# Attention tail of the even layer: MoBA head pairing and value product, unit scheduling, and filler shares

A Trainium2 kernel in Tile, reviewed for correctness before it was run.

## The reference

~~~python
import math
import jax, jax.numpy as jnp
from jax import lax
import numpy as np
D_MODEL = 1024
BATCH = 1
SEQ = 256
DEPTH = 2
HEAD_DIM = 64
N_HEADS_DIFF = 8
N_HEADS_MOBA = 8
DIFF_HALF = HEAD_DIM // 2
MOBA_BLOCK = 256
MOBA_TOPK = 3
MOBA_Q_CHUNK = 64
ATTN_Q_BLOCK = 128
GMLP_CHUNK = 128
GMLP_GROUPS = 8
GMLP_WIDTH = 512
CONV_CH = 512
CONV_KERNEL = 31
D_FF = -(-8 * D_MODEL // (3 * 256)) * 256
ROPE_THETA = 10000.0
EPS = 1e-6
N_EVEN = (DEPTH + 1) // 2
N_ODD = DEPTH // 2
EVEN_IN = 3 * N_HEADS_DIFF * HEAD_DIM + 3 * N_HEADS_MOBA * HEAD_DIM
EVEN_OUT = (N_HEADS_DIFF + N_HEADS_MOBA) * HEAD_DIM
ODD_IN = 2 * GMLP_WIDTH + 2 * CONV_CH
ODD_OUT = GMLP_WIDTH + CONV_CH
kernel_name = "hybrid_diffattn_moba_gmlp_conformer_block"
def rms_norm(x, g):
    xf = x.astype(jnp.float32)
    y = xf * lax.rsqrt(jnp.mean(xf * xf, axis=-1, keepdims=True) + EPS)
    return (y * g.astype(jnp.float32)).astype(x.dtype)
def layer_norm(x, g, b):
    xf = x.astype(jnp.float32)
    mu = jnp.mean(xf, axis=-1, keepdims=True)
    xc = xf - mu
    y = xc * lax.rsqrt(jnp.mean(xc * xc, axis=-1, keepdims=True) + EPS)
    return (y * g.astype(jnp.float32) + b.astype(jnp.float32)).astype(x.dtype)
def rope_tables(dim):
    inv = 1.0 / (ROPE_THETA ** (jnp.arange(0, dim, 2, dtype=jnp.float32) / dim))
    ang = jnp.arange(SEQ, dtype=jnp.float32)[:, None] * inv[None, :]
    return jnp.cos(ang), jnp.sin(ang)
def apply_rope(x, cos, sin):
    x1, x2 = jnp.split(x, 2, axis=-1)
    c = cos.astype(x.dtype)
    s = sin.astype(x.dtype)
    return jnp.concatenate([x1 * c - x2 * s, x2 * c + x1 * s], axis=-1)
def diff_attention(q, k, v, lam):
    B, H = q.shape[0], q.shape[1]
    nq = SEQ // ATTN_Q_BLOCK
    scale = DIFF_HALF ** -0.5
    qb = jnp.moveaxis(q.reshape(B, H, 2, nq, ATTN_Q_BLOCK, DIFF_HALF), 3, 0)
    kpos = jnp.arange(SEQ)
    def block(args):
        q_blk, i = args
        s = jnp.einsum('bhmqd,bhmkd->bhmqk', q_blk, k).astype(jnp.float32) * scale
        qpos = i * ATTN_Q_BLOCK + jnp.arange(ATTN_Q_BLOCK)
        s = jnp.where(kpos[None, :] <= qpos[:, None], s, -jnp.inf)
        p = jax.nn.softmax(s, axis=-1)
        w = p[:, :, 0] - lam * p[:, :, 1]
        return jnp.einsum('bhqk,bhkd->bhqd', w.astype(v.dtype), v)
    out = lax.map(block, (qb, jnp.arange(nq)))
    return jnp.moveaxis(out, 0, 2).reshape(B, H, SEQ, HEAD_DIM)
def moba_attention(q, k, v):
    B, H, S, D = q.shape
    nb = -(-S // MOBA_BLOCK)
    pad = nb * MOBA_BLOCK - S
    kp = jnp.pad(k, ((0, 0), (0, 0), (0, pad), (0, 0)))
    vp = jnp.pad(v, ((0, 0), (0, 0), (0, pad), (0, 0)))
    kb = kp.reshape(B, H, nb, MOBA_BLOCK, D)
    vb = vp.reshape(B, H, nb, MOBA_BLOCK, D)
    kbar = jnp.mean(kb.astype(jnp.float32), axis=3)
    qblk = jnp.arange(S) // MOBA_BLOCK
    gate = jnp.einsum('bhsd,bhnd->bhsn', q.astype(jnp.float32), kbar)
    past = jnp.arange(nb)[None, :] < qblk[:, None]
    gate = jnp.where(past, gate, -jnp.inf)
    kk = min(MOBA_TOPK, nb)
    _, idx = lax.top_k(gate, kk)
    nc = S // MOBA_Q_CHUNK
    qc = jnp.moveaxis(q.reshape(B, H, nc, MOBA_Q_CHUNK, D), 2, 0)
    ic = jnp.moveaxis(idx.reshape(B, H, nc, MOBA_Q_CHUNK, kk), 2, 0)
    bi = jnp.arange(B)[:, None, None, None]
    hi = jnp.arange(H)[None, :, None, None]
    scale = D ** -0.5
    offs = jnp.arange(MOBA_BLOCK)
    def chunk(args):
        q_c, idx_c, c = args
        q0 = c * MOBA_Q_CHUNK
        j = q0 // MOBA_BLOCK
        k_sel = kb[bi, hi, idx_c]
        v_sel = vb[bi, hi, idx_c]
        s_sel = jnp.einsum('bhqd,bhqnkd->bhqnk', q_c, k_sel).astype(jnp.float32) * scale
        valid = jnp.arange(kk) < j
        s_sel = jnp.where(valid[None, None, None, :, None], s_sel, -jnp.inf)
        k_own = lax.dynamic_slice_in_dim(kp, j * MOBA_BLOCK, MOBA_BLOCK, axis=2)
        v_own = lax.dynamic_slice_in_dim(vp, j * MOBA_BLOCK, MOBA_BLOCK, axis=2)
        s_own = jnp.einsum('bhqd,bhkd->bhqk', q_c, k_own).astype(jnp.float32) * scale
        qpos = q0 + jnp.arange(MOBA_Q_CHUNK)
        kpos = j * MOBA_BLOCK + offs
        s_own = jnp.where(kpos[None, :] <= qpos[:, None], s_own, -jnp.inf)
        s_all = jnp.concatenate([s_sel.reshape(B, H, MOBA_Q_CHUNK, kk * MOBA_BLOCK), s_own], axis=-1)
        p = jax.nn.softmax(s_all, axis=-1).astype(v.dtype)
        p_sel = p[..., :kk * MOBA_BLOCK].reshape(B, H, MOBA_Q_CHUNK, kk, MOBA_BLOCK)
        p_own = p[..., kk * MOBA_BLOCK:]
        return (jnp.einsum('bhqnk,bhqnkd->bhqd', p_sel, v_sel)
                + jnp.einsum('bhqk,bhkd->bhqd', p_own, v_own))
    out = lax.map(chunk, (qc, ic, jnp.arange(nc)))
    return jnp.moveaxis(out, 0, 2).reshape(B, H, S, D)
def even_mixer(h, w_in, w_out, qn_g, kn_g, lq1, lk1, lq2, lk2, subln_g, mqn_g, mkn_g, lambda_init):
    B, S, _ = h.shape
    nd = N_HEADS_DIFF * HEAD_DIM
    nm = N_HEADS_MOBA * HEAD_DIM
    proj = h @ w_in
    dq, dk, dv, mq, mk, mv = jnp.split(proj, [nd, 2 * nd, 3 * nd, 3 * nd + nm, 3 * nd + 2 * nm], axis=-1)
    cos32, sin32 = rope_tables(DIFF_HALF)
    dq = dq.reshape(B, S, N_HEADS_DIFF, 2, DIFF_HALF).transpose(0, 2, 3, 1, 4)
    dk = dk.reshape(B, S, N_HEADS_DIFF, 2, DIFF_HALF).transpose(0, 2, 3, 1, 4)
    dq = apply_rope(rms_norm(dq, qn_g), cos32, sin32)
    dk = apply_rope(rms_norm(dk, kn_g), cos32, sin32)
    dv = dv.reshape(B, S, N_HEADS_DIFF, HEAD_DIM).transpose(0, 2, 1, 3)
    f32 = jnp.float32
    lam = (jnp.exp(jnp.sum(lq1.astype(f32) * lk1.astype(f32)))
           - jnp.exp(jnp.sum(lq2.astype(f32) * lk2.astype(f32))) + lambda_init)
    a = diff_attention(dq, dk, dv, lam)
    a = rms_norm(a, subln_g) * (1.0 - lambda_init)
    cos64, sin64 = rope_tables(HEAD_DIM)
    mq = mq.reshape(B, S, N_HEADS_MOBA, HEAD_DIM).transpose(0, 2, 1, 3)
    mk = mk.reshape(B, S, N_HEADS_MOBA, HEAD_DIM).transpose(0, 2, 1, 3)
    mv = mv.reshape(B, S, N_HEADS_MOBA, HEAD_DIM).transpose(0, 2, 1, 3)
    mq = apply_rope(rms_norm(mq, mqn_g), cos64, sin64)
    mk = apply_rope(rms_norm(mk, mkn_g), cos64, sin64)
    m = moba_attention(mq, mk, mv)
    out = jnp.concatenate([a, m], axis=1)
    out = out.transpose(0, 2, 1, 3).reshape(B, S, EVEN_OUT)
    return out @ w_out
def odd_mixer(h, w_in, b_in, w_out, ln_g, ln_b, w_s, b_s, conv_w, conv_b, cln_g, cln_b):
    B, S, _ = h.shape
    proj = h @ w_in + b_in
    gz, ca, cg = jnp.split(proj, [2 * GMLP_WIDTH, 2 * GMLP_WIDTH + CONV_CH], axis=-1)
    gu, gv = jnp.split(jax.nn.gelu(gz), 2, axis=-1)
    gv = layer_norm(gv, ln_g, ln_b)
    nc = S // GMLP_CHUNK
    gvc = gv.reshape(B, nc, GMLP_CHUNK, GMLP_GROUPS, GMLP_WIDTH // GMLP_GROUPS)
    tri = jnp.tril(jnp.ones((GMLP_CHUNK, GMLP_CHUNK), dtype=bool))
    wm = jnp.where(tri[None], w_s, jnp.zeros_like(w_s))
    sg = jnp.einsum('gts,bcsgd->bctgd', wm, gvc) + b_s.T[None, None, :, :, None]
    c_out = gu * sg.reshape(B, S, GMLP_WIDTH)
    c = ca * jax.nn.sigmoid(cg)
    c = lax.conv_general_dilated(c, conv_w[:, None, :], window_strides=(1,),
                                 padding=[(CONV_KERNEL - 1, 0)],
                                 dimension_numbers=('NWC', 'WIO', 'NWC'),
                                 feature_group_count=CONV_CH) + conv_b
    d_out = jax.nn.silu(layer_norm(c, cln_g, cln_b))
    return jnp.concatenate([c_out, d_out], axis=-1) @ w_out
def swiglu(h, w_in, w_out):
    g, u = jnp.split(h @ w_in, 2, axis=-1)
    return (jax.nn.silu(g) * u) @ w_out
def setup_inputs(seed: int = 0) -> dict:
    key = jax.random.key(seed)
    ks = jax.random.split(key, 32)
    def nrm(k, shape, scale):
        return jax.random.normal(k, shape, jnp.float32) * scale
    return {
        "x": nrm(ks[0], (BATCH, SEQ, D_MODEL), 1.0),
        "attn_norm_g": 1.0 + nrm(ks[1], (DEPTH, D_MODEL), 0.02),
        "ffn_norm_g": 1.0 + nrm(ks[2], (DEPTH, D_MODEL), 0.02),
        "ffn_w_in": nrm(ks[3], (DEPTH, D_MODEL, 2 * D_FF), D_MODEL ** -0.5),
        "ffn_w_out": nrm(ks[4], (DEPTH, D_FF, D_MODEL), D_FF ** -0.5),
        "even_w_in": nrm(ks[5], (N_EVEN, D_MODEL, EVEN_IN), D_MODEL ** -0.5),
        "even_w_out": nrm(ks[6], (N_EVEN, EVEN_OUT, D_MODEL), EVEN_OUT ** -0.5),
        "diff_q_norm_g": 1.0 + nrm(ks[7], (N_EVEN, DIFF_HALF), 0.02),
        "diff_k_norm_g": 1.0 + nrm(ks[8], (N_EVEN, DIFF_HALF), 0.02),
        "diff_lambda_q1": nrm(ks[9], (N_EVEN, DIFF_HALF), 0.1),
        "diff_lambda_k1": nrm(ks[10], (N_EVEN, DIFF_HALF), 0.1),
        "diff_lambda_q2": nrm(ks[11], (N_EVEN, DIFF_HALF), 0.1),
        "diff_lambda_k2": nrm(ks[12], (N_EVEN, DIFF_HALF), 0.1),
        "diff_subln_g": 1.0 + nrm(ks[13], (N_EVEN, HEAD_DIM), 0.02),
        "moba_q_norm_g": 1.0 + nrm(ks[14], (N_EVEN, HEAD_DIM), 0.02),
        "moba_k_norm_g": 1.0 + nrm(ks[15], (N_EVEN, HEAD_DIM), 0.02),
        "odd_w_in": nrm(ks[16], (N_ODD, D_MODEL, ODD_IN), D_MODEL ** -0.5),
        "odd_b_in": nrm(ks[17], (N_ODD, ODD_IN), 0.02),
        "odd_w_out": nrm(ks[18], (N_ODD, ODD_OUT, D_MODEL), ODD_OUT ** -0.5),
        "gmlp_ln_g": 1.0 + nrm(ks[19], (N_ODD, GMLP_WIDTH), 0.02),
        "gmlp_ln_b": nrm(ks[20], (N_ODD, GMLP_WIDTH), 0.02),
        "gmlp_w_s": nrm(ks[21], (N_ODD, GMLP_GROUPS, GMLP_CHUNK, GMLP_CHUNK), GMLP_CHUNK ** -0.5),
        "gmlp_b_s": 1.0 + nrm(ks[22], (N_ODD, GMLP_GROUPS, GMLP_CHUNK), 0.02),
        "conv_w": nrm(ks[23], (N_ODD, CONV_KERNEL, CONV_CH), CONV_KERNEL ** -0.5),
        "conv_b": nrm(ks[24], (N_ODD, CONV_CH), 0.02),
        "conv_ln_g": 1.0 + nrm(ks[25], (N_ODD, CONV_CH), 0.02),
        "conv_ln_b": nrm(ks[26], (N_ODD, CONV_CH), 0.02),
    }
def reference(x, attn_norm_g, ffn_norm_g, ffn_w_in, ffn_w_out, even_w_in, even_w_out,
              diff_q_norm_g, diff_k_norm_g, diff_lambda_q1, diff_lambda_k1,
              diff_lambda_q2, diff_lambda_k2, diff_subln_g, moba_q_norm_g, moba_k_norm_g,
              odd_w_in, odd_b_in, odd_w_out, gmlp_ln_g, gmlp_ln_b, gmlp_w_s, gmlp_b_s,
              conv_w, conv_b, conv_ln_g, conv_ln_b):
    for i in range(DEPTH):
        h = rms_norm(x, attn_norm_g[i])
        if i % 2 == 0:
            e = i // 2
            lambda_init = 0.8 - 0.6 * math.exp(-0.3 * i)
            mix = even_mixer(h, even_w_in[e], even_w_out[e], diff_q_norm_g[e], diff_k_norm_g[e],
                             diff_lambda_q1[e], diff_lambda_k1[e], diff_lambda_q2[e], diff_lambda_k2[e],
                             diff_subln_g[e], moba_q_norm_g[e], moba_k_norm_g[e], lambda_init)
        else:
            o = i // 2
            mix = odd_mixer(h, odd_w_in[o], odd_b_in[o], odd_w_out[o], gmlp_ln_g[o], gmlp_ln_b[o],
                            gmlp_w_s[o], gmlp_b_s[o], conv_w[o], conv_b[o], conv_ln_g[o], conv_ln_b[o])
        x = x + mix
        x = x + swiglu(rms_norm(x, ffn_norm_g[i]), ffn_w_in[i], ffn_w_out[i])
    return x
_first_inputs = setup_inputs
def setup_inputs(seed=0):
    import zlib
    import numpy as np
    out = dict(_first_inputs(seed))
    spreads = {}
    factors = {'ffn_norm_g': 3.028,
     'diff_q_norm_g': 4.672,
     'diff_k_norm_g': 4.283,
     'diff_lambda_q2': 8.0,
     'diff_subln_g': 4.683,
     'moba_q_norm_g': 8.0,
     'moba_k_norm_g': 8.0,
     'odd_b_in': 4.587,
     'gmlp_ln_g': 8.0,
     'gmlp_ln_b': 8.0,
     'gmlp_b_s': 8.0,
     'conv_b': 4.279,
     'conv_ln_g': 7.603,
     'conv_ln_b': 8.0}
    for name, (base, spread) in spreads.items():
        noise = np.random.default_rng([zlib.crc32(name.encode()), seed]).standard_normal(out[name].shape)
        drawn = base * np.exp(spread * noise) if base else spread * noise
        out[name] = __import__('jax').numpy.asarray(drawn.astype(out[name].dtype))
    for name, factor in factors.items():
        out[name] = (out[name] * factor).astype(out[name].dtype)
    return out
_narrow_inputs = setup_inputs
def setup_inputs(seed=0):
    out = dict(_narrow_inputs(seed))
    wider = {'gmlp_ln_g': 10.03,
     'gmlp_ln_b': 9.6,
     'gmlp_b_s': 6.78,
     'conv_ln_g': 6.52,
     'conv_ln_b': 6.65}
    for name, times in wider.items():
        mean = out[name].mean()
        out[name] = (mean + times * (out[name] - mean)).astype(out[name].dtype)
    return out
_drawn_inputs = setup_inputs
def setup_inputs(seed=0):
    import zlib
    import numpy as np
    out = dict(_drawn_inputs(seed))
    spreads = {}
    factors = {}
    for name, (base, spread) in spreads.items():
        noise = np.random.default_rng([zlib.crc32(name.encode()), seed]).standard_normal(out[name].shape)
        drawn = base * np.exp(spread * noise) if base else spread * noise
        out[name] = __import__('jax').numpy.asarray(drawn.astype(out[name].dtype))
    for name, factor in factors.items():
        out[name] = (out[name] * factor).astype(out[name].dtype)
    return out
~~~

## The kernel before

This version passed the check below.

Parts that the change does not touch are left out, as marked.

~~~python
import math
from collections import deque
from contextlib import ExitStack
import numpy as np
import concourse.bass as bass
import concourse.tile as tile
from concourse import mybir
from concourse.masks import make_identity
from concourse._compat import with_exitstack
F32 = mybir.dt.float32
FR = mybir.dt.float32r
AF = mybir.ActivationFunctionType
ALU = mybir.AluOpType
AX = mybir.AxisListType
P = 128
S = 256
D = 1024
KT = D // P
MT = S // P
FF = 2816
FT = FF // P
NH = 8
EPS = 1e-6
NEG = -3.0e38
TAPS = 31
WRAW = 3
LOOK = 2
PACE = (3, 1, 2, 1)
WARM = (5, 4)
PUMPS = (0, 9, 7)
SCALE_FROM, T_FROM = 1, 2
SCALE_AT = 4
T_AT = 3
LAG = 2
AHEAD = 10
SHARES = (5, 4, 4, 5, 4, 1, 7, 5, 1, 1, 5, 4, 0, 1, 5, 0, 3, 2, 2, 7, 2)
SPLITS = ((2, 3, 7), (12, 4, 0), (7, 3, 5))
N_T0 = (5, 4, 5)
N_T1 = (10, 5, 10)
TAP_RATE = 0.55
N_DIAG = 12
SOME = (3, 4, 1, 2, 1)
LAMBDA_INIT = 0.8 - 0.6 * math.exp(-0.3 * 0)
@with_exitstack
def trunk_kernel(ctx: ExitStack, tc: tile.TileContext, a: dict, out: bass.AP):
    nc = tc.nc
    consts = ctx.enter_context(tc.tile_pool(name="consts", bufs=1))
    wraw = ctx.enter_context(tc.tile_pool(name="wraw", bufs=WRAW))
    wsplit = ctx.enter_context(tc.tile_pool(name="wsplit", bufs=8))
    act = ctx.enter_context(tc.tile_pool(name="act", bufs=1))
    small = ctx.enter_context(tc.tile_pool(name="small", bufs=3))
    pmm = ctx.enter_context(tc.tile_pool(name="pmm", bufs=4, space=bass.MemoryType.PSUM))
    def mm_bank():
        return pmm.tile([P, 512], F32, name="mm")
    def scratch():
        return act.tile([P, 512], F32, name="scr", tag="scr", bufs=6)
    xs = act.tile([P, MT, D], F32, name="xs")
# ... lines 58 to 61 left out
    class Block:
        def __init__(self, src, rows_, cols, axis, lo_engine):
            self.src, self.rows, self.cols, self.axis = src, rows_, cols, axis
            self.lo_engine = [lo_engine or nc.vector] * 2
            self.per = rows_ // 2
            self.parts, self.left = [None, None], [1, 1]
            self.index, self.loaded, self.pair = len(plan), False, None
        def load(self, pieces=1):
            if self.loaded:
                return
            self.loaded = True
            self.raw = wraw.tile([P, 2048], F32, name="raw").rearrange("p (a b) -> p a b", a=self.rows)
            for i in range(pieces):
                rs = slice(i * self.rows // pieces, (i + 1) * self.rows // pieces)
                nc.sync.dma_start(self.raw[:, rs, :], self.src[:, rs, :])
        def half(self, f):
            if self.parts[f] is None:
                n = self.rows * self.cols // 2
                hr = self.per if self.axis == "k" else self.rows
                self.parts[f] = tuple(wsplit.tile([P, 1024], FR, name=name)[:, :n].rearrange("p (a b) -> p a b", a=hr)
                                      for name in ("whi", "wlo"))
            return self.parts[f]
        def source(self, f):
# ... lines 85 to 87 left out
            return self.raw[:, :, f * c:(f + 1) * c]
        def split_hi(self, f, r=slice(None)):
            nc.scalar.activation(self.half(f)[0][:, r], self.source(f)[:, r], AF.Copy)
        def split_lo(self, f, r=slice(None)):
            hi, lo = self.half(f)
            self.lo_engine[f].tensor_tensor(lo[:, r], self.source(f)[:, r], hi[:, r].bitcast(F32), op=ALU.subtract)
        def split_row(self, i, lo_engine):
            f, r = i // self.per, slice(i % self.per, i % self.per + 1)
            self.split_hi(f, r)
            self.lo_engine[f] = lo_engine
# ... lines 98 to 111 left out
        def at(self, i, cols=None):
            f, r = (i // self.per, i % self.per) if self.axis == "k" else (cols, i)
            while at_block[0] < self.index:
                at_block[0] += 1
# ... lines 116 to 120 left out
    def pump(n):
        for _ in range(min(n, len(todo))):
            b, f, step = todo.popleft()
            step(f)
# ... lines 125 to 128 left out
    def tick(n):
        for _ in range(n):
# ... lines 131 to 133 left out
            for b in background:
                b()
    def plan_w(key, src, k0, kn, c0, cn, axis="k", lo_engine=None):
        b = Block(src[k0 * P:(k0 + kn) * P, c0:c0 + cn].rearrange("(k p) n -> p k n", p=P), kn, cn, axis, lo_engine)
        plan.append(b)
        blocks[key] = b
# ... lines 140 to 142 left out
    def plan_ffn(layer):
        for j in range(FT // 2):
            for part in range(2):
                plan_w((f"f{layer}", j, part), a["ffn_w_in"][layer], 0, KT, part * FF + j * 256, 256, "c" if j else "k")
        plan_out(f"fo{layer}", a["ffn_w_out"][layer], FT)
    for name, c0 in (("dk", 512), ("dq", 0), ("dv", 1024), ("mk", 2048), ("mq", 1536), ("mv", 2560)):
        for h in range(2):
            plan_w((name, h), a["even_w_in"][0], 4 * h, 4, c0, 512)
# ... lines 151 to 164 left out
    plan_ffn(1)
    def passes(ps, lhs, rhs, first, last):
        nc.tensor.matmul(ps, lhs[0], rhs[0], start=first, stop=False)
        nc.tensor.matmul(ps, lhs[0], rhs[1], start=False, stop=False)
        nc.tensor.matmul(ps, lhs[1], rhs[0], start=False, stop=last)
        tick(rhs[0].shape[-1] // 256)
    def passes_T(bank, w, x, k):
        nc.tensor.matmul(bank, w[0], x[2][:, k, :, :].rearrange("p a b -> p (a b)"), start=k == 0, stop=False)
        nc.tensor.matmul(bank[:, :S], w[1], x[0][:, k, :], start=False, stop=k == KT - 1)
        tick(1)
    def split(hi, lo, src):
        nc.scalar.activation(hi, src, AF.Copy)
        nc.vector.tensor_tensor(lo, src, hi.bitcast(F32), op=ALU.subtract)
    def in_order(*engines):
        region = ExitStack()
        region.enter_context(tc.manual_schedule(engines={getattr(mybir.EngineType, e) for e in engines}))
        return region
    start = in_order("DVE", "Activation", "Pool")
    held[0] = True
    ident = consts.tile([P, P], F32, name="ident")
    make_identity(nc, ident)
# ... lines 186 to 201 left out
    vec = consts.tile([P, 64], F32, name="vec")
    def load_vecs(names):
        vec_rows = scratch()[:64, :P]
        for name, src in vec_src:
            if name in names:
                nc.sync.dma_start(vec_rows[rows[name]:rows[name] + src.shape[0], :], src)
        return vec_rows
    def col(name, i):
        return vec[:, rows[name] + i:rows[name] + i + 1]
    def bcast(ap, parts=P):
        return bass.AP(tensor=ap.tensor, offset=ap.offset, ap=[[0, parts]] + [list(x) for x in ap.ap])
    neg_half = consts.tile([P, 16], F32, name="neg_half")
    nc.gpsimd.memset(neg_half, -0.5)
    mask = consts.tile([P, S], F32, name="mask")
# ... lines 216 to 220 left out
    def rsqrt_mean(dst, ss, n, width):
        t = small.tile([P, width], F32, name="ms", tag=f"ms{width}")
# ... lines 223 to 226 left out
    def row_factor(ss):
        t = small.tile([P, 2], F32, name="st2")
        nc.vector.tensor_scalar(t[:, 0:1], ss[:, 0:1], ss[:, 1:2], 1.0 / D, op0=ALU.add, op1=ALU.mult)
        nc.vector.tensor_scalar(t[:, 1:2], t[:, 0:1], EPS, None, op0=ALU.add)
        r = small.tile([P, 1], F32, name="rm")
        nc.gpsimd.tensor_tensor(r, t[:, 1:2], neg_half[:, :1], op=ALU.pow)
        return r
    def new_xT():
        x = act.tile([P, KT, 2, S], FR, name="xT", tag="xT")
        return x[:, :, 0, :], x[:, :, 1, :], x
    def gain_rows(src):
        g = act.tile([P, D], F32, name="gB", tag="gB", bufs=1)
# ... lines 239 to 255 left out
    def run(steps):
        for _ in steps:
            pass
    def out_step(lhs, w, k, i, m, n, ps, first, last):
        ms = slice(m * P, (m + 1) * P)
        wt = w.at(i)
# ... lines 262 to 275 left out
    BY_COLS = [(n, k) for n in range(2) for k in range(4)]
    BY_BLOCK = [(n, k) for k0 in (0, 2) for n in range(2) for k in (k0, k0 + 1)]
    def close(site, lhs, ws, k0, pss, gB, ptag, tail0=True):
        xT = new_xT()
        ss = [small.tile([P, 2], F32, name="ss") for _ in range(MT)]
# ... lines 281 to 310 left out
    class FeedForward:
        def __init__(self, layer, fp, ptag):
            self.layer = layer
            self.hT = (fp.tile([P, FT, S], FR, name="hT_hi"), fp.tile([P, FT, S], FR, name="hT_lo"))
# ... lines 315 to 374 left out
    with tc.tile_pool(name="attn", bufs=1) as ap, tc.tile_pool(name="pat", bufs=1, space=bass.MemoryType.PSUM) as pat:
        def tq():
            return pat.tile([P, 512], F32, name="tq", tag="tq", bufs=3)
        cold = pat.tile([P, 512], F32, name="po", tag="po")
# ... lines 379 to 399 left out
        def fold_gain(name, src, n, c0, g0):
            h = n // 2
            g = gains[:, g0:g0 + n]
            gC[name] = ap.tile([P, MT, n], F32, name=f"gC_{name}")
            gS[name] = ap.tile([P, MT, n], F32, name=f"gS_{name}")
# ... lines 405 to 411 left out
        def x_T(m, n):
            pts[m, n] = pt = tq()
            for j in range(4):
                nc.tensor.transpose(pt[:, j * P:(j + 1) * P], xs[:, m, (4 * n + j) * P:(4 * n + j + 1) * P], ident)
        def x_split(m, n, js=range(4)):
            ms = slice(m * P, (m + 1) * P)
            pt = pts[m, n]
            for j in js:
                nc.scalar.activation(xT[0][:, 4 * n + j, ms], pt[:, j * P:(j + 1) * P], AF.Copy, scale=col("attn_g", 4 * n + j))
            for j in js:
                k = 4 * n + j
                nc.vector.scalar_tensor_tensor(xT[1][:, k, ms], pt[:, j * P:(j + 1) * P], col("attn_g", k),
                                               xT[0][:, k, ms].bitcast(F32), op0=ALU.mult, op1=ALU.subtract)
        ps_dk = [mm_bank() for _ in range(MT)]
        def dk(m, k):
            ms = slice(m * P, (m + 1) * P)
            passes(ps_dk[m], (xT[0][:, k, ms], xT[1][:, k, ms]), w_dk[k // 4].at(k % 4), k == 0, k == KT - 1)
        def row(k, engine=nc.vector):
            w_dk[k // 4].split_row(k % 4, engine)
# ... lines 431 to 458 left out
        ss = [small.tile([P, 2], F32, name="ss") for _ in range(MT)]
        def squares(m):
            for n in range(2):
                square(m, n, ss[m])
            rx.append(row_factor(ss[m]))
        T, scales = {}, {}
        def qk_prep(name, ps, m, n, want_scaled):
            nh = 512 // n
            h = n // 2
            if name not in T:
                T[name] = ap.tile([P, 4, S], F32, name=f"T_{name}")
                scales[name] = []
            sq = scratch()
            nc.scalar.activation(sq, ps, AF.Square, scale=rx[m])
            t1 = ap.tile([P, 512], F32, name="t1", tag="t1", bufs=2)
            t2 = scratch()
            psv = ps.rearrange("p (a b) -> p a b", b=n)
            t1v = t1.rearrange("p (a b) -> p a b", b=n)
            t2v = t2.rearrange("p (a b) -> p a b", b=n)
            c = gC[name][:, m, None, :].to_broadcast([P, nh, n])
            s = gS[name][:, m, None, :].to_broadcast([P, nh, n])
            ss = small.tile([P, 16], F32, name="ssh")
            nc.vector.tensor_reduce(ss[:, :nh], sq.rearrange("p (a b) -> p a b", b=n), axis=AX.X, op=ALU.add)
            ms_ = small.tile([P, 16], F32, name="msh")
            nc.vector.tensor_scalar(ms_[:, :nh], ss[:, :nh], 1.0 / n, EPS, op0=ALU.mult, op1=ALU.add)
            rs = ap.tile([P, 16], F32, name="rsh", tag="rsh", bufs=4)
            nc.gpsimd.tensor_tensor(rs[:, :nh], ms_[:, :nh], neg_half[:, :nh], op=ALU.pow)
            nc.vector.scalar_tensor_tensor(t1v, psv, rx[m], c, op0=ALU.mult, op1=ALU.mult)
            nc.vector.scalar_tensor_tensor(t2v[:, :, :h], psv[:, :, h:], rx[m], s[:, :, :h], op0=ALU.mult, op1=ALU.mult)
            nc.vector.scalar_tensor_tensor(t2v[:, :, h:], psv[:, :, :h], rx[m], s[:, :, h:], op0=ALU.mult, op1=ALU.mult)
            nc.vector.tensor_tensor(t1, t1, t2, op=ALU.add)
            if want_scaled:
                def scaled():
                    nc.vector.tensor_tensor(t1v, t1v, rs[:, :nh, None].to_broadcast([P, nh, n]), op=ALU.mult)
            else:
                def scaled():
                    sc = ap.tile([P, 16], F32, name="sc_neg", tag="sc_neg", bufs=4)
                    nc.vector.tensor_scalar(sc[:, :nh], rs[:, :nh], -(n ** -0.5), None, op0=ALU.mult)
                    scales[name].append(sc)
            return t1, scaled
        def qk_T(name, t1, m):
            pt = tq()
            for j in range(4):
                nc.tensor.transpose(pt[:, j * P:(j + 1) * P], t1[:, j * P:(j + 1) * P], ident)
            nc.scalar.activation(T[name][:, :, m * P:(m + 1) * P], pt.rearrange("p (a b) -> p a b", b=P), AF.Copy)
        dk(0, 4)
        x_split(1, 1)
# ... lines 506 to 521 left out
        pump(PUMPS[0])
        prep("dk", ps_dk[0], 0, 32, True)
        pump(PUMPS[1])
        prep("dk", ps_dk[1], 1, 32, True)
        pump(PUMPS[2])
        held[0] = False
        start.close()
        lvec = ap.tile([P, P], F32, name="lvec").rearrange("p (a b) -> p a b", a=4)
        for i, name in enumerate(("diff_lambda_q1", "diff_lambda_k1", "diff_lambda_q2", "diff_lambda_k2")):
            nc.sync.dma_start(lvec[:, i, :], bcast(a[name][0]))
        sub_rows = ap.tile([1, P], F32, name="sub_rows").rearrange("p (a b) -> p a b", a=2)
        nc.sync.dma_start(sub_rows[:, 0, :], a["diff_subln_g"])
        nc.sync.dma_start(sub_rows[:, 1, :], a["diff_subln_g"])
        cT = (ap.tile([P, KT, S], FR, name="cT_hi"), ap.tile([P, KT, S], FR, name="cT_lo"))
        V = {"dv": [], "mv": []}
        def v_prep(name, ps, m):
            v = ap.tile([P, 512], F32, name=name, tag=name, bufs=2)
            nc.scalar.activation(v, ps, AF.Copy, scale=rx[m])
            V[name].append(v)
        def weights(qT, kT, sc, m, f, u, banks, n):
            kn = (m + 1) * P
            parts = len(banks)
            e = ap.tile([P, 2, 2, S], F32, name="e", tag="e", bufs=4)
            sums = small.tile([P, 4], F32, name="sums", tag="sums", bufs=6)
            nmax = small.tile([P, 4], F32, name="nmax")
            for b in range(2):
                for i, ps in enumerate(banks):
                    rows_ = slice(f * 64 + i * n, f * 64 + (i + 1) * n)
                    nc.tensor.matmul(ps[:, b * kn:(b + 1) * kn], qT[rows_, 2 * u + b, m * P:(m + 1) * P],
                                     kT[rows_, 2 * u + b, :kn], start=True, stop=True)
            for i, ps in enumerate(banks):
                sm = ap.tile([P, 2, S], F32, name="sm", tag="sm", bufs=2)
                for b in range(2):
                    q = 2 * i + b
                    h = parts * (4 * u + 2 * b + f) + i
                    nc.vector.tensor_tensor_reduce(sm[:, b, :kn], ps[:, b * kn:(b + 1) * kn], mask[:, S - kn:], sc[:, h:h + 1],
                                                   3.0e38, ALU.add, ALU.min, nmax[:, q:q + 1])
                    nc.scalar.activation(e[:, i, b, :kn], sm[:, b, :kn], AF.Exp, bias=nmax[:, q:q + 1], scale=-1.0,
                                         accum_out=sums[:, q:q + 1])
            return e, sums
        def transposed(e, m):
            kb = m + 1
            pt = tq()
            for f in range(2):
                for b in range(kb):
                    nc.tensor.transpose(pt[:, (f * kb + b) * P:(f * kb + b + 1) * P], e[:, 0, f, b * P:(b + 1) * P], ident)
            wT = ap.tile([P, 512], F32, name="wT", tag="wT", bufs=2)
            nc.scalar.activation(wT[:, :2 * kb * P], pt[:, :2 * kb * P], AF.Copy)
            return wT
        def values(wT, m, f, u, v, po):
            kb = m + 1
            for i in range(2):
                h = 4 * u + 2 * i + f
                for b in range(kb):
                    nc.tensor.matmul(po[:, h * 64:(h + 1) * 64], wT[:, (i * kb + b) * P:(i * kb + b + 1) * P],
                                     v[b][:, h * 64:(h + 1) * 64], start=b == 0, stop=b == kb - 1)
        class DiffPair:
            late = LAG + 3
            def __init__(self, m, p, po, r):
                self.m, self.f, self.u, self.last, self.po, self.r = m, p % 2, p // 2, p == 3, po, r
            def start(self):
                m, f, u = self.m, self.f, self.u
                kn = (m + 1) * P
                self.e, sums = weights(T["dq"], T["dk"], scales["dq"][m], m, f, u, [tq(), mm_bank()], 32)
                sv = sums.rearrange("p (a b) -> p a b", a=2)
                rv = self.r[:, :, 2 * u:2 * u + 2, f]
                nc.vector.reciprocal(rv, sv)
                c = small.tile([P, 2], F32, name="dc")
                nc.vector.scalar_tensor_tensor(c, sv[:, 0, :], neg_lam, rv[:, 1, :], op0=ALU.mult, op1=ALU.mult)
                for f in range(2):
                    nc.vector.scalar_tensor_tensor(self.e[:, 0, f, :kn], self.e[:, 1, f, :kn], c[:, f:f + 1], self.e[:, 0, f, :kn],
                                                   op0=ALU.mult, op1=ALU.add)
            def middle(self):
                self.wT = transposed(self.e, self.m)
            def end(self):
                values(self.wT, self.m, self.f, self.u, V["dv"], self.po)
                if self.last:
                    self.o = diff_out(self.po, self.r)
            def finish(self):
                if self.last:
                    heads_T(self.o, self.m, 0, sub_g)
        class MobaPair:
            late = LAG + 2
            def __init__(self, m, p, po, r):
                self.m, self.f, self.u, self.last, self.po, self.r = m, p % 2, p // 2, p == 3, po, r
            def start(self):
                m, f, u = self.m, self.f, self.u
                self.e, sums = weights(T["mq"], T["mk"], scales["mq"][m], m, f, u, [tq()], 64)
                nc.vector.reciprocal(self.r[:, 2 * u:2 * u + 2, f], sums[:, :2])
            def middle(self):
                self.wT = transposed(self.e, self.m)
            def end(self):
                values(self.wT, self.m, self.f, self.u, V["mv"], self.po)
                if self.last:
                    self.o = moba_out(self.po, self.r)
            def finish(self):
                if self.last:
                    heads_T(self.o, self.m, 4, None)
        def run_units(units, filler):
            for t in range(len(SHARES)):
                for i, u in enumerate(units):
                    if t - i == u.late:
                        u.finish()
                for lag, step in ((LAG + 1, "end"), (LAG, "middle"), (0, "start")):
                    if 0 <= t - lag < len(units):
                        getattr(units[t - lag], step)()
                for _ in range(SHARES[t]):
                    next(filler, None)
            run(filler)
        def heads_T(o, m, j0, scale):
            pt = tq()
            for j in range(4):
                nc.tensor.transpose(pt[:, j * P:(j + 1) * P], o[:, j * P:(j + 1) * P], ident)
            ms = slice(m * P, (m + 1) * P)
            ptv = pt.rearrange("p (a b) -> p a b", b=P)
            hi, lo = cT[0][:, j0:j0 + 4, ms], cT[1][:, j0:j0 + 4, ms]
            if scale is None:
                split(hi, lo, ptv)
            else:
                nc.scalar.activation(hi, ptv, AF.Copy, scale=scale)
                nc.vector.scalar_tensor_tensor(lo, ptv, scale, hi.bitcast(F32), op0=ALU.mult, op1=ALU.subtract)
        def diff_out(po, r):
            o = scratch()
            ov = o.rearrange("p (a b) -> p a b", b=64)
            nc.vector.tensor_tensor(ov, po.rearrange("p (a b) -> p a b", b=64), r[:, 0, :, :].rearrange("p a b -> p (a b)")[:, :, None].to_broadcast([P, NH, 64]),
                                    op=ALU.mult)
            sq = scratch()
            nc.scalar.activation(sq, o, AF.Square)
            ss = small.tile([P, NH], F32, name="oss")
            nc.vector.tensor_reduce(ss, sq.rearrange("p (a b) -> p a b", b=64), axis=AX.X, op=ALU.add)
            rs = small.tile([P, NH], F32, name="ors")
            rsqrt_mean(rs, ss, 64, NH)
            nc.vector.tensor_tensor(ov, ov, rs[:, :, None].to_broadcast([P, NH, 64]), op=ALU.mult)
            return o
        def moba_out(po, r):
            o = scratch()
            nc.vector.tensor_tensor(o.rearrange("p (a b) -> p a b", b=64), po.rearrange("p (a b) -> p a b", b=64),
                                    r.rearrange("p a b -> p (a b)")[:, :, None].to_broadcast([P, NH, 64]), op=ALU.mult)
            return o
        def project(ws, m):
            ps = mm_bank()
            ms = slice(m * P, (m + 1) * P)
            for k in range(KT):
                passes(ps, (xT[0][:, k, ms], xT[1][:, k, ms]), ws[k // 4].at(k % 4), k == 0, k == KT - 1)
                if k < KT - 1:
                    yield None
            yield ps
        def projections(jobs):
            for name in jobs:
                ws = [blocks[name, h] for h in range(2)]
                for m in range(MT):
                    turn = turns[0]
                    turns[0] += 1
                    for k, ps in enumerate(project(ws, m)):
                        if k == SCALE_AT and turn >= SCALE_FROM and to_scale:
                            to_scale.popleft()()
                        if k == T_AT and turn >= T_FROM and pending:
                            qk_T(*pending.popleft())
                        if ps is None:
                            yield
                    if name in ("dv", "mv"):
                        v_prep(name, ps, m)
                    else:
                        prep(name, ps, m, 32 if name[0] == "d" else 64, name[1] == "k")
                    yield
        run(projections(("dq",)))
        lsum = ap.tile([P, 4], F32, name="lsum")
        ljunk = scratch()[:, :32]
        for i in range(2):
            nc.vector.tensor_tensor_reduce(ljunk, lvec[:, 2 * i, :], lvec[:, 2 * i + 1, :], 1.0, 0.0,
                                           ALU.mult, ALU.add, lsum[:, i:i + 1])
        lexp = ap.tile([P, 2], F32, name="lexp")
        nc.scalar.activation(lexp, lsum[:, 0:2], AF.Exp)
        neg_lam = ap.tile([P, 1], F32, name="neg_lam")
        nc.vector.tensor_tensor(lsum[:, 2:3], lexp[:, 1:2], lexp[:, 0:1], op=ALU.subtract)
        nc.vector.tensor_scalar(neg_lam, lsum[:, 2:3], -LAMBDA_INIT, None, op0=ALU.add)
        sub_g = ap.tile([P, 1], F32, name="sub_g")
        pt = tq()
        nc.tensor.transpose(pt[:, :1], sub_rows.rearrange("o a b -> o (a b)"), ident[:1, :1])
        nc.vector.tensor_scalar(sub_g, pt[:, :1], 1.0 - LAMBDA_INIT, None, op0=ALU.mult)
        run(projections(("dv",)))
        def chain(*gens):
            for g in gens:
                yield from g
        pss, ws_b = [], []
        def out_steps():
            pss.extend(acc4())
            ws = [blocks["eo", k0] for k0 in (0, 2)]
            for m in range(MT):
                for k in range(4):
                    for n in range(2):
                        out_step(cT, ws[k // 2], k, k % 2, m, n, pss[m][n], k == 0, False)
                        yield
            ws_b.extend([blocks["eo", k0] for k0 in (4, 6)])
            yield from tail_steps(cT, ws_b, 4, 0, pss, BY_COLS)
        units = []
        for m in range(MT):
            po = pat.tile([P, 512], F32, name="po", tag="po")
            r = ap.tile([P, 2, NH // 2, 2], F32, name="dr", tag="dr", bufs=2)
            units += [DiffPair(m, p, po, r) for p in range(4)]
        for m in range(MT):
            po = pat.tile([P, 512], F32, name="po", tag="po")
            r = ap.tile([P, NH // 2, 2], F32, name="mr", tag="mr", bufs=2)
            units += [MobaPair(m, p, po, r) for p in range(4)]
        gB = gain_rows(a["ffn_norm_g"][0])
        filler = chain(projections(("mk", "mq", "mv")), out_steps())
        for _ in range(AHEAD):
            next(filler)
        run_units(units, filler)
        xT, follow = close(0, cT, ws_b, 4, pss, gB, tq, tail0=False)
    mid = ExitStack()
    mp = mid.enter_context(tc.tile_pool(name="mid", bufs=1))
    wsT = mp.tile([P, NH, P], F32, name="wsT")
    biasT = mp.tile([P, 4, P], F32, name="biasT")
    cw = mp.tile([P, TAPS, 4], F32, name="cw")
    cw2 = mp.tile([P, 2, TAPS * 4], F32, name="cw2")
    bv = mp.tile([P, 512], F32, name="bv")
    ones = mp.tile([P, P], F32, name="ones")
    diag = mp.tile([P, N_DIAG, 2, P], FR, name="diag")
    def tap_diag(d, t, ct):
        for i in range(2):
            nc.scalar.activation(d[:, i, :], ident, AF.Copy, scale=cw2[:, i, t * 4 + ct:t * 4 + ct + 1])
    def odd_setup(ptag):
        vec_rows = load_vecs([n for n, _ in vec_src])
        nc.sync.dma_start(bv, bcast(a["odd_b_in"][0, 512:1024]))
        nc.gpsimd.memset(ones, 1.0)
        def load_ws(g0):
            ws = scratch()
            nc.sync.dma_start(ws.rearrange("p (a b) -> p a b", b=P), a["gmlp_w_s"][0, g0:g0 + 4].rearrange("g t s -> t g s"))
            return ws
        def ws_T(ws, g0):
            pt = ptag()
            for g in range(4):
                nc.tensor.transpose(pt[:, g * P:(g + 1) * P], ws[:, g * P:(g + 1) * P], ident)
            nc.scalar.activation(wsT[:, g0:g0 + 4, :], pt.rearrange("p (a b) -> p a b", b=P), AF.Copy)
            nc.gpsimd.affine_select(out=wsT[:, g0:g0 + 4, :], in_=wsT[:, g0:g0 + 4, :], compare_op=ALU.is_ge, fill=0.0, base=0,
                                    pattern=[[0, 4], [1, P]], channel_multiplier=-1)
        ws0 = load_ws(0)
        yield
        pt = ptag()
        nc.tensor.transpose(pt[:, :nvec], vec_rows[:nvec, :], ident[:nvec, :nvec])
        nc.vector.tensor_copy(vec[:, 8:nvec], pt[:, 8:nvec])
        ws_T(ws0, 0)
        ws1 = load_ws(4)
        yield
        ws_T(ws1, 4)
        bs = scratch()
        for h in range(2):
            src = a["gmlp_b_s"][0, h:, :]
            nc.sync.dma_start(bs[h * 64:(h + 1) * 64, :].rearrange("p (a b) -> p a b", b=P),
                              bass.AP(tensor=src.tensor, offset=src.offset, ap=[[0, 64], [2 * P, 4], [1, P]]))
        yield
        pr = ptag()
        for g in range(NH):
            h = g % 2
            nc.tensor.matmul(pr[h * 64:(h + 1) * 64, (g // 2) * P:(g // 2 + 1) * P], ones[:, :64], wsT[:, g, :],
                             start=True, stop=True)
        for p in range(4):
            nc.vector.scalar_tensor_tensor(biasT[:, p, :], pr[:, p * P:(p + 1) * P], col("ln_b", p),
                                           bs[:, p * P:(p + 1) * P], op0=ALU.mult, op1=ALU.add)
        cw_rows = scratch()
        nc.sync.dma_start(cw_rows[:TAPS * 4, :P], a["conv_w"][0].rearrange("t (k p) -> (t k) p", p=P))
        yield
        pt = ptag()
        nc.tensor.transpose(pt[:, :TAPS * 4], cw_rows[:TAPS * 4, :P], ident[:TAPS * 4, :TAPS * 4])
        cwf = cw.rearrange("p a b -> p (a b)")
        nc.vector.tensor_copy(cwf, pt[:, :TAPS * 4])
        hi = mp.tile([P, TAPS * 4], FR, name="cw_hi")
        nc.scalar.activation(hi, cwf, AF.Copy)
        nc.vector.tensor_copy(cw2[:, 0, :], hi.bitcast(F32))
        nc.vector.tensor_tensor(cw2[:, 1, :], cwf, hi.bitcast(F32), op=ALU.subtract)
        for t in range(N_DIAG):
            tap_diag(diag[:, t], t, 3)
        yield
    with tc.tile_pool(name="ffn0", bufs=1) as fp, tc.tile_pool(name="pf0", bufs=1, space=bass.MemoryType.PSUM) as pf:
        def tq():
            return pf.tile([P, 512], F32, name="tq", tag="tq", bufs=3)
        pace[0] = PACE[1]
        ff = FeedForward(0, fp, tq)
        follow(ff.first_steps(xT, 0), tq)
        ff.rest(xT, odd_setup(tq))
        gB = gain_rows(a["attn_norm_g"][1])
        xT, follow = close(1, ff.hT, ff.ws, FT - 4, ff.pss, gB, tq)
    with tc.tile_pool(name="odd", bufs=1) as op, tc.tile_pool(name="pod", bufs=1, space=bass.MemoryType.PSUM) as pod:
        def tq():
            return pod.tile([P, 512], F32, name="tq", tag="tq", bufs=1)
        pace[0] = PACE[2]
        cT = (op.tile([P, KT, S], FR, name="oT_hi"), op.tile([P, KT, S], FR, name="oT_lo"))
# ... lines 810 to 812 left out
        gn = op.tile([P, MT, 512], F32, name="gn")
        w_gv = [blocks["gv", h] for h in range(2)]
        def gv_steps(m):
            ps = mm_bank()
            ms = slice(m * P, (m + 1) * P)
            for k in range(KT):
                passes(ps, (xT[0][:, k, ms], xT[1][:, k, ms]), w_gv[k // 4].at(k % 4), k == 0, k == KT - 1)
                yield
            nc.vector.tensor_tensor(gn[:, m, :], ps, bv, op=ALU.add)
        gv_stat = [None] * MT
        def gv_stats(m):
            gv = gn[:, m, :]
            nc.scalar.activation(gv, gv, AF.Gelu_apprx_tanh)
            st = small.tile([P, 6], F32, name="st")
            nc.vector.bn_stats(st, gv)
            gv_stat[m] = mv_ = small.tile([P, 2], F32, name="mv_")
            nc.vector.bn_aggr(mv_, st)
        def gv_norm(m):
            gv, mv_ = gn[:, m, :], gv_stat[m]
            rs = small.tile([P, 1], F32, name="gvr")
            rsqrt_mean(rs, mv_[:, 1:2], 1, 1)
            nc.vector.tensor_scalar(gv, gv, mv_[:, 0:1], rs, op0=ALU.subtract, op1=ALU.mult)
        cacc = [pod.tile([P, 512], F32, name=f"cv{i}") for i in range(3)]
        turn = [0]
# ... lines 837 to 840 left out
        cpad = op.tile([P, 4, S + TAPS - 1], F32, name="cpad")
        nc.gpsimd.memset(cpad[:, :, :TAPS - 1], 0.0)
        conv = op.tile([P, 4, S], F32, name="conv")
        c_hi = op.tile([P, S + TAPS - 1], FR, name="c_hi")
        c_lo = op.tile([P, S + TAPS - 1], FR, name="c_lo")
        def taps_pe(ct):
            ps = mm_bank()
            for t in range(TAPS):
                d = diag[:, t] if t < N_DIAG else diag2[:, t - N_DIAG]
                passes(ps[:, :S], (d[:, 0, :], d[:, 1, :]), (c_hi[:, t:t + S], c_lo[:, t:t + S]), t == 0, t == TAPS - 1)
                if t < TAPS - 1:
                    yield
            nc.vector.tensor_scalar(conv[:, ct, :], ps[:, :S], col("conv_b", ct), None, op0=ALU.add)
        live, credit = deque(), [0.0]
        def tap_dve():
            i = min(range(min(2, len(live))), key=lambda i: (live[i][1], i))
            ct, t = live[i]
            del live[i]
            acc = cacc[ct][:, :S]
            if t == 0:
                nc.vector.tensor_scalar(acc, cpad[:, ct, 0:S], cw[:, 0, ct:ct + 1], col("conv_b", ct), op0=ALU.mult, op1=ALU.add)
            else:
                nc.vector.scalar_tensor_tensor(conv[:, ct, :] if t == TAPS - 1 else acc, cpad[:, ct, t:t + S],
                                               cw[:, t, ct:ct + 1], acc, op0=ALU.mult, op1=ALU.add)
            if t < TAPS - 1:
                live.append((ct, t + 1))
# ... lines 867 to 873 left out
        def gated(j):
            wa, wg = blocks["ca", j], blocks["cg", j]
            for f in range(2):
# ... lines 877 to 879 left out
                ct = 2 * j + f
                sgm = scratch()[:, :S]
                with tc.high_priority(30):
                    sigmoid = nc.scalar.activation(sgm, ps[:, :S], AF.Sigmoid, bias=col("b_in", 12 + ct))
                    nc.vector.scalar_tensor_tensor(cpad[:, ct, TAPS - 1:], ps[:, S:], col("b_in", 8 + ct), sgm,
                                                   op0=ALU.add, op1=ALU.mult)
                    if ct == 3:
                        split(c_hi, c_lo, cpad[:, ct, :])
                    else:
                        live.append((ct, 0))
            return sigmoid
        guT = op.tile([P, 4, S], F32, name="guT")
# ... lines 892 to 916 left out
        diag2 = op.tile([P, TAPS - N_DIAG, 2, P], FR, name="diag2")
# ... lines 918 to 931 left out
        with tc.issue_after(last.ins):
            nc.scalar.activation(small.tile([P, 2], F32, name="st2")[:, 0:1], ident[:, 0:1], AF.Silu)
# ... lines 934 to 958 left out
        def scale(m, csum):
            var = pm[:, S + m:S + m + 1]
            nc.tensor.matmul(var, csum, ones[:, 0:1], start=True, stop=True)
            rs = small.tile([P, 1], F32, name="cvr")
# ... lines 963 to 1025 left out
    with tc.tile_pool(name="ffn1", bufs=1) as fp, tc.tile_pool(name="pf1", bufs=1, space=bass.MemoryType.PSUM) as pf:
        def tq():
            return pf.tile([P, 512], F32, name="tq", tag="tq", bufs=3)
# ... lines 1029 to 1053 left out
_INS = ['x', 'attn_norm_g', 'ffn_norm_g', 'ffn_w_in', 'ffn_w_out', 'even_w_in', 'even_w_out',
# ... lines 1055 to 1058 left out
def kernel(**inputs):
# ... lines 1060 to 1066 left out
    for name, v in arrays.items():
        args[name[3:]] = nc.dram_tensor(name, v.shape, mybir.dt.from_np(v.dtype), kind="ExternalInput").ap()
    out = nc.dram_tensor("out_0", (1, S, D), F32, kind="ExternalOutput").ap()
# ... lines 1070 to 1075 left out
~~~

## The change

The MoBA half of the even mixer is rewritten so that its value product comes out already transposed. The softmax weights are normalised in place, each pair is heads 2p and 2p+1, and `V` becomes the stationary operand, so `po` holds features on partitions and is split straight into `cT[:, 4:]`. That removes `moba_out`, the MoBA `heads_T` transposes and their late step. The pipeline shrinks to 19 trips, `SHARES` is retuned to use exactly the available filler, and the remaining diff `finish` moves behind each trip's filler so that TensorE has work while `diff_out` runs.

~~~diff
--- before.py
+++ after.py
@@ -32,9 +32,9 @@
 SCALE_AT = 4
 T_AT = 3
 LAG = 2
 AHEAD = 10
-SHARES = (5, 4, 4, 5, 4, 1, 7, 5, 1, 1, 5, 4, 0, 1, 5, 0, 3, 2, 2, 7, 2)
+SHARES = (5, 4, 4, 5, 4, 1, 7, 5, 2, 2, 4, 3, 2, 3, 3, 2, 1, 2, 3)
 SPLITS = ((2, 3, 7), (12, 4, 0), (7, 3, 5))
 N_T0 = (5, 4, 5)
 N_T1 = (10, 5, 10)
 TAP_RATE = 0.55
@@ -567,12 +567,11 @@
                     nc.tensor.transpose(pt[:, (f * kb + b) * P:(f * kb + b + 1) * P], e[:, 0, f, b * P:(b + 1) * P], ident)
             wT = ap.tile([P, 512], F32, name="wT", tag="wT", bufs=2)
             nc.scalar.activation(wT[:, :2 * kb * P], pt[:, :2 * kb * P], AF.Copy)
             return wT
-        def values(wT, m, f, u, v, po):
+        def values(wT, m, heads, v, po):
             kb = m + 1
-            for i in range(2):
-                h = 4 * u + 2 * i + f
+            for i, h in enumerate(heads):
                 for b in range(kb):
                     nc.tensor.matmul(po[:, h * 64:(h + 1) * 64], wT[:, (i * kb + b) * P:(i * kb + b + 1) * P],
                                      v[b][:, h * 64:(h + 1) * 64], start=b == 0, stop=b == kb - 1)
         class DiffPair:
@@ -593,54 +592,72 @@
                                                    op0=ALU.mult, op1=ALU.add)
             def middle(self):
                 self.wT = transposed(self.e, self.m)
             def end(self):
-                values(self.wT, self.m, self.f, self.u, V["dv"], self.po)
+                values(self.wT, self.m, (4 * self.u + self.f, 4 * self.u + self.f + 2), V["dv"], self.po)
                 if self.last:
                     self.o = diff_out(self.po, self.r)
             def finish(self):
                 if self.last:
                     heads_T(self.o, self.m, 0, sub_g)
         class MobaPair:
-            late = LAG + 2
-            def __init__(self, m, p, po, r):
-                self.m, self.f, self.u, self.last, self.po, self.r = m, p % 2, p // 2, p == 3, po, r
+            late = None
+            def __init__(self, m, p, po):
+                self.m, self.p, self.last, self.po = m, p, p == 3, po
             def start(self):
-                m, f, u = self.m, self.f, self.u
-                self.e, sums = weights(T["mq"], T["mk"], scales["mq"][m], m, f, u, [tq()], 64)
-                nc.vector.reciprocal(self.r[:, 2 * u:2 * u + 2, f], sums[:, :2])
+                m, p = self.m, self.p
+                kn = (m + 1) * P
+                self.e = ap.tile([P, 2, 2, S], F32, name="e", tag="e", bufs=4)
+                sums = small.tile([P, 4], F32, name="sums", tag="sums", bufs=6)
+                nmax = small.tile([P, 4], F32, name="nmax")
+                banks = [tq(), tq()]
+                for f in range(2):
+                    rows_ = slice(f * 64, (f + 1) * 64)
+                    nc.tensor.matmul(banks[f][:, :kn], T["mq"][rows_, p, m * P:(m + 1) * P], T["mk"][rows_, p, :kn],
+                                     start=True, stop=True)
+                sm = ap.tile([P, 2, S], F32, name="sm", tag="sm", bufs=2)
+                for f in range(2):
+                    h = 2 * p + f
+                    nc.vector.tensor_tensor_reduce(sm[:, f, :kn], banks[f][:, :kn], mask[:, S - kn:], scales["mq"][m][:, h:h + 1],
+                                                   3.0e38, ALU.add, ALU.min, nmax[:, f:f + 1])
+                    nc.scalar.activation(self.e[:, 0, f, :kn], sm[:, f, :kn], AF.Exp, bias=nmax[:, f:f + 1], scale=-1.0,
+                                         accum_out=sums[:, f:f + 1])
+                r = sums[:, 2:]
+                nc.vector.reciprocal(r, sums[:, :2])
+                for f in range(2):
+                    nc.vector.tensor_scalar(self.e[:, 0, f, :kn], self.e[:, 0, f, :kn], r[:, f:f + 1], None, op0=ALU.mult)
             def middle(self):
                 self.wT = transposed(self.e, self.m)
             def end(self):
-                values(self.wT, self.m, self.f, self.u, V["mv"], self.po)
+                m, p, kb = self.m, self.p, self.m + 1
+                for b in range(kb):
+                    for f in range(2):
+                        h = 2 * p + f
+                        nc.tensor.matmul(self.po[f * 64:(f + 1) * 64, p * P:(p + 1) * P], V["mv"][b][:, h * 64:(h + 1) * 64],
+                                         self.wT[:, (f * kb + b) * P:(f * kb + b + 1) * P], start=b == 0, stop=b == kb - 1)
                 if self.last:
-                    self.o = moba_out(self.po, self.r)
-            def finish(self):
-                if self.last:
-                    heads_T(self.o, self.m, 4, None)
+                    ms = slice(m * P, (m + 1) * P)
+                    split(cT[0][:, 4:, ms], cT[1][:, 4:, ms], self.po.rearrange("p (a b) -> p a b", b=P))
         def run_units(units, filler):
             for t in range(len(SHARES)):
-                for i, u in enumerate(units):
-                    if t - i == u.late:
-                        u.finish()
                 for lag, step in ((LAG + 1, "end"), (LAG, "middle"), (0, "start")):
                     if 0 <= t - lag < len(units):
                         getattr(units[t - lag], step)()
                 for _ in range(SHARES[t]):
                     next(filler, None)
+                for i, u in enumerate(units):
+                    if t - i == u.late:
+                        u.finish()
             run(filler)
         def heads_T(o, m, j0, scale):
             pt = tq()
             for j in range(4):
                 nc.tensor.transpose(pt[:, j * P:(j + 1) * P], o[:, j * P:(j + 1) * P], ident)
             ms = slice(m * P, (m + 1) * P)
             ptv = pt.rearrange("p (a b) -> p a b", b=P)
             hi, lo = cT[0][:, j0:j0 + 4, ms], cT[1][:, j0:j0 + 4, ms]
-            if scale is None:
-                split(hi, lo, ptv)
-            else:
-                nc.scalar.activation(hi, ptv, AF.Copy, scale=scale)
-                nc.vector.scalar_tensor_tensor(lo, ptv, scale, hi.bitcast(F32), op0=ALU.mult, op1=ALU.subtract)
+            nc.scalar.activation(hi, ptv, AF.Copy, scale=scale)
+            nc.vector.scalar_tensor_tensor(lo, ptv, scale, hi.bitcast(F32), op0=ALU.mult, op1=ALU.subtract)
         def diff_out(po, r):
             o = scratch()
             ov = o.rearrange("p (a b) -> p a b", b=64)
             nc.vector.tensor_tensor(ov, po.rearrange("p (a b) -> p a b", b=64), r[:, 0, :, :].rearrange("p a b -> p (a b)")[:, :, None].to_broadcast([P, NH, 64]),
@@ -651,13 +668,8 @@
             nc.vector.tensor_reduce(ss, sq.rearrange("p (a b) -> p a b", b=64), axis=AX.X, op=ALU.add)
             rs = small.tile([P, NH], F32, name="ors")
             rsqrt_mean(rs, ss, 64, NH)
             nc.vector.tensor_tensor(ov, ov, rs[:, :, None].to_broadcast([P, NH, 64]), op=ALU.mult)
-            return o
-        def moba_out(po, r):
-            o = scratch()
-            nc.vector.tensor_tensor(o.rearrange("p (a b) -> p a b", b=64), po.rearrange("p (a b) -> p a b", b=64),
-                                    r.rearrange("p a b -> p (a b)")[:, :, None].to_broadcast([P, NH, 64]), op=ALU.mult)
             return o
         def project(ws, m):
             ps = mm_bank()
             ms = slice(m * P, (m + 1) * P)
@@ -720,10 +732,9 @@
             r = ap.tile([P, 2, NH // 2, 2], F32, name="dr", tag="dr", bufs=2)
             units += [DiffPair(m, p, po, r) for p in range(4)]
         for m in range(MT):
             po = pat.tile([P, 512], F32, name="po", tag="po")
-            r = ap.tile([P, NH // 2, 2], F32, name="mr", tag="mr", bufs=2)
-            units += [MobaPair(m, p, po, r) for p in range(4)]
+            units += [MobaPair(m, p, po) for p in range(4)]
         gB = gain_rows(a["ffn_norm_g"][0])
         filler = chain(projections(("mk", "mq", "mv")), out_steps())
         for _ in range(AHEAD):
             next(filler)
~~~

## The check

The check is the build for the chip, then a run in the instruction-level simulator with its race detector on. The run must end, and the outputs must be finite and agree with the reference within bounds. The ways it can end:

A. it passes
B. a data race: two accesses to the same memory (SBUF, PSUM or DRAM) that nothing orders, a PSUM bank conflict among them
C. a semaphore race: a wait that different increments can meet, or an increment or clear that is not ordered with a wait and can change what the wait sees
D. deadlock or hang: instructions wait on each other for ever, whether the build finds the cycle, the simulator stops, or the run times out
E. NaN or inf turns up in an output or on the way
F. wrong values: finite, but they differ from the reference by more than the check allows
G. a read of memory that was never written or still holds another tile's data, or an access out of bounds
H. the build refuses the kernel: no space, an operand or instruction that the hardware rules do not allow, or a check of the builder such as low-precision accumulation
I. the chip stops the program with an error

## The review, before the run

**Filler against `cT`, diff half (highest risk).** `cT` is written piecewise by `heads_T` and by the new MoBA `split`. It is read by `out_step` from the filler. Tile orders a read only behind writes already issued in program order, so the emission order must be counted.

- `project` gives seven `None` and one `ps`, so each (name, m) costs 8 steps. `mk`, `mq` and `mv` over two m are steps 1–48.
- `out_steps` loops `for m`, `for k in range(4)`, `for n in range(2)`. Steps 49–56 read `cT[:, 0:4]` for m=0, steps 57–64 read it for m=1, and 65–72 are the m=0 tail on k=4..7.
- `AHEAD` plus cumulative `SHARES` after t=0..18 is 15, 19, 23, 28, 32, 33, 40, 45, 47, 49, 53, 56, 58, 61, 64, 66, 67, 69, 72. The total of 72 equals 48+16+8, which confirms the count.

`DiffPair.late` is still `LAG + 3` = 5, so unit 3 finishes at t=8 and unit 7 at t=12. `u.finish()` now follows `next(filler, None)`.

- m=0: `heads_T` is emitted after step 47 and the first reader is step 49, at t=9. Safe.
- m=1: at t=12 the share is 2, so steps 57 and 58 run first. They are `out_step(cT, ..., k=0, m=1, n=0)` and then `n=1`. `heads_T(self.o, 1, 0, sub_g)` comes after them.

Those passes read `cT[0][:, 0, 128:256]` and `cT[1][:, 0, 128:256]` before any write to those columns. The slot exists, since m=0 was written at t=8, but no RAW edge can be made. The later write only gets a WAR edge behind the matmuls.

The old code called `finish` at the top of t=12, had a share of 0 there, and reached step 57 at t=13.

`cT_hi` and `cT_lo` have their own tags in the `attn` pool, so in the visible code no earlier tile owned those bytes. They hold the NaN fill. TensorE accumulates NaN into `pss[1][0]` and `pss[1][1]`, which poisons the second half of the rows.

**MoBA half of `cT`.** Unit 11 ends at the start of t=14, and step 65 is at t=15. The m=1 tail comes in `close`, after unit 15's end at t=18. Safe.

**Inputs of MoBA units.** Unit 8 starts after step 45. The last `qk_T` (`mq`, m=1) is at step 44 and its scale is earlier. `V["mv"]` is complete at step 48, and the first MoBA `end` is at t=11 after step 53. Safe.

**Trip count.** Unit 15 starts at 15, reaches middle at 17 and end at 18. Nineteen trips suffice. `late = None` never matches, so the missing MoBA `finish` is not called.

**PSUM.** The score matmuls use different row tiles and now two separate `tq` banks. The Trainium skill's PSUM page permits the value groups for f=0 and f=1 to interleave in `po`, because they lie in different quadrants and zero regions go by bank and quadrant. Later p clear only bits, and earlier groups are complete. `split` reads `po` on ScalarE, then on VectorE behind `hi`, so the two are ordered. `po` is reused in order through its single slot.

**Slots.** Three `tq` slots cover two score banks and one transpose. `e` has three live of four. `scr` keeps `o` for two trips, with room. Program order is a valid schedule, so no cycle appears.

**Indices and numerics.** Head `2p+f` sits at rows `f*64` of block p in `T`. `wT` index `f*kb+b` matches `transposed`. The output row `p*128+f*64+d` matches the `w_out` row order. `r = sums[:, 2:]` is written by `reciprocal` before use, and the in-place scaling covers exactly `:kn`.

**Least trust:** the order of the filler loop and `u.finish()` at t=12. The remaining doubt is whether the tool reports the NaN or names the unwritten read.

A 5%, B 2%, C 1%, D 3%, E 52%, F 3%, G 31%, H 2%, I 1%

Forecast: E.

## The result

The version read memory that it had not written, or went out of bounds.

~~~text
RuntimeError: Attempt to read data for sbuf tensor cT_hi_394 (id: 81) accessed memory that's uninitialized
~~~

## The repair

A later version passed the same check. Against the failing version:

~~~diff
--- before.py
+++ after.py
@@ -27,19 +27,19 @@
 LOOK = 2
 PACE = (3, 1, 2, 1)
 WARM = (5, 4)
 PUMPS = (0, 9, 7)
 SCALE_FROM, T_FROM = 1, 2
 SCALE_AT = 4
 T_AT = 3
 LAG = 2
 AHEAD = 10
-SHARES = (5, 4, 4, 5, 4, 1, 7, 5, 2, 2, 4, 3, 2, 3, 3, 2, 1, 2, 3)
+SHARES = (5, 4, 4, 5, 4, 1, 7, 5, 2, 2, 4, 3, 0, 4, 4, 2, 1, 2, 3)
 SPLITS = ((2, 3, 7), (12, 4, 0), (7, 3, 5))
 N_T0 = (5, 4, 5)
 N_T1 = (10, 5, 10)
 TAP_RATE = 0.55
 N_DIAG = 12
 SOME = (3, 4, 1, 2, 1)
 LAMBDA_INIT = 0.8 - 0.6 * math.exp(-0.3 * 0)
 @with_exitstack
 def trunk_kernel(ctx: ExitStack, tc: tile.TileContext, a: dict, out: bass.AP):
~~~

## Why

**The fault.** The filler reads the m=1, diff half of `cT` before `heads_T` for that half has been issued. Two edits together cause it. In `run_units`, the block holding `u.finish()` moved from before `next(filler, None)` to after it. In `SHARES`, the entry for t=12 went from 0 to 2.

**The count.** Each (name, m) job in `projections` costs 8 calls of `next`, so `mk`, `mq` and `mv` take calls 1–48. In `out_steps`, calls 49–56 are the m=0 passes on k=0..3, and calls 57–64 are the m=1 passes.

`AHEAD` gives 10 calls. With the failing `SHARES`, the calls made by the end of t=11 number 56, and by the end of t=12 they number 58.

Unit 7 is the last `DiffPair` of m=1. Its `late` is `LAG + 3` = 5, so it finishes at t=12. That finish runs `heads_T(self.o, self.m, 0, sub_g)`, the writer of `cT[0][:, 0:4, 128:256]` and the matching columns of `cT[1]`.

**The order at t=12.** The steps of the units come first. Calls 57 and 58 follow, which are the m=1, k=0 passes for n=0 and n=1. `u.finish()` comes last.

Tile can make a read wait only for writes already issued, so these matmuls get no edge to `heads_T`. They read columns that no instruction has written. `passes` takes `lhs[0]` first, which agrees with a message that names `cT_hi`. The m=0 half had been written at t=8, so the tile already had its slot.

**Why the version before passed.** Its finish came first in the trip, its share at t=12 was 0, and its call 57 came at t=13.

By the count, either edit without the other keeps the order. With the old order of the loop, the finish precedes calls 57 and 58. With the old shares, m=0 is finished at t=8 after call 46 and m=1 at t=12 after call 56. Neither combination was run.

**The repair.** The only change is in `SHARES`: the entries for t=12, 13 and 14 go from 2, 3, 3 to 0, 4, 4. The count stands at 56 through t=12, so `heads_T` for m=1 is issued before call 57, which now falls in t=13. After t=14 the count is 64 in both versions, and the total remains 72.

Calls 57 and 58 are the only calls that move across unit 7's finish. Call 61 also moves, from t=13 to t=14, but its diff columns were issued at t=12 in both versions. The run that passes therefore points to this order, and to nothing in the MoBA rewrite. The new score banks, the in-place normalisation, the transposed value product, the split of `po` and the `values` signature are the same in the failing and passing versions.

**Cure or silence.** This is a cure for this schedule: the read now has a real earlier write to wait for. The finish still follows the filler, however, and correctness rests on the numbers in `AHEAD` and `SHARES`. Another tuning could break it again. Moving the finish back before the filler would also give the right order here (not run).

**Not settled.** The message gives no column, trip or instruction. Part of `out_step` and the whole of `tail_steps` are left out, so the exact slice read is inferred from the call `out_step(cT, ws[k // 2], k, k % 2, m, n, pss[m][n], k == 0, False)` and from `passes`.

## On a chip

Yes, by the code: calls 57 and 58 would multiply whatever bytes lay in those columns, with nothing to make them wait for `heads_T`, so the k=0 contribution to rows 128–255 of the even mixer's output would be computed from bytes that are not this run's data, and nothing shown would raise an error. What SBUF would hold there on a chip is not shown.

## The review in hindsight

The review found the cause, down to calls 57 and 58 at t=12 running before unit 7's finish, but it chose E and gave G 31%.

The step that went wrong is "TensorE accumulates NaN into `pss[1][0]` and `pss[1][1]`". It assumed that the read would be let through and that the fault would first appear as a NaN further on. The tool refused the read itself.

The review had already worked out that the matmuls read columns "before any write to those columns". The question was how the check fails first, and the read comes before any NaN result. Its closing doubt, "whether the tool reports the NaN or names the unwritten read", was the right question and was answered the wrong way.

The step that decided the cause was summing `AHEAD` and `SHARES` trip by trip and setting them against `late`. The places it cleared, namely the PSUM groups in `po`, the `tq` slots and the head indices, are unchanged in the version that passed.

## What to carry to other kernels

When producers and consumers are interleaved by hand-tuned counts, add the counts up and check that every write is issued before the first call that reads it, for each half of the tile. Tile orders a read only behind writes already issued; if the consumer is traced first, no dependency exists to save it. Recheck this whenever the order inside the driving loop or the counts change, because edits that are harmless alone may break the order together. When a traced read precedes its only write, expect this simulator to be able to refuse the read itself, before any NaN shows in a result.
